# A change to a kernel

A Trainium2 kernel in raw Bass. Each change is traced through the code before it is run; then its result is given, and at the end why.

## The inputs

From the reference program:

~~~python
D_MODEL = 2048
BATCH = 1
SEQ = 256
DEPTH = 1
CONV_DIM = D_MODEL
CONV_WIDTH = 3
GDN_K_HEADS = 16
GDN_V_HEADS = 32
GDN_K_DIM = D_MODEL // GDN_K_HEADS
GDN_V_DIM = D_MODEL // GDN_V_HEADS
GDN_QK_WIDTH = GDN_K_HEADS * GDN_K_DIM
GDN_V_WIDTH = GDN_V_HEADS * GDN_V_DIM
GDN_CONV_WIDTH = 4
GDN_CHUNK = 64
FOX_HEADS = 16
FOX_DIM = D_MODEL // FOX_HEADS
FOX_WIDTH = FOX_HEADS * FOX_DIM
Q_BLOCK = 128
D_FF = 4 * D_MODEL
LN_EPS = 1e-5
NORM_EPS = 1e-6
DEEPNORM_ALPHA = (2 * DEPTH) ** 0.25
DEEPNORM_BETA = (8 * DEPTH) ** -0.25
SPLIT_SIZES = (CONV_DIM, CONV_DIM, CONV_DIM,
               GDN_QK_WIDTH, GDN_QK_WIDTH, GDN_V_WIDTH, GDN_V_WIDTH,
               GDN_V_HEADS, GDN_V_HEADS,
               FOX_WIDTH, FOX_WIDTH, FOX_WIDTH, FOX_HEADS,
               D_MODEL, D_MODEL, D_MODEL)
IN_WIDTH = sum(SPLIT_SIZES)
kernel_name = 'hybrid_conv_gdn_fox_gated_merge_deepnorm_adaln'
~~~

The reference program's inputs, by name, type and shape:

~~~text
x: float32 [1, 256, 2048]
c: float32 [1, 2048]
w_ada: float32 [1, 2048, 12288]
b_ada: float32 [1, 12288]
w_in: float32 [1, 2048, 26704]
conv_w: float32 [1, 3, 2048]
gdn_conv_w: float32 [1, 4, 6144]
gdn_a_log: float32 [1, 32]
gdn_dt_bias: float32 [1, 32]
gdn_norm_w: float32 [1, 64]
fox_f_bias: float32 [1, 16]
w_branch_a: float32 [1, 2048, 2048]
w_branch_b: float32 [1, 2048, 2048]
w_branch_c: float32 [1, 2048, 2048]
w_o: float32 [1, 2048, 2048]
ln1_g: float32 [1, 2048]
ln1_b: float32 [1, 2048]
w_ff1: float32 [1, 2048, 8192]
w_ff2: float32 [1, 8192, 2048]
ln2_g: float32 [1, 2048]
ln2_b: float32 [1, 2048]
~~~

## The kernel

This version passes the check below. Parts that the changes do not touch are left out, as marked.

~~~python
import concourse.bass as bass
from concourse import mybir
from contextlib import ExitStack
import math
F32 = mybir.dt.float32
F32R = mybir.dt.float32r
ALU = mybir.AluOpType
ACT = mybir.ActivationFunctionType
P = 128
S = 256
MT = S // P
D = 2048
KT = D // P
NC = 512
NCH = D // NC
BPC = NC // P
UK = 2
UPJ = KT // UK
RAWS = 4
PARTS = 4
LEAD = 3
U2 = 4
DFF = 4 * D
VH = 32
DV = D // VH
FH = 16
KPC = BPC
VPC = NC // DV
QH = MT * VPC // KPC
BK = 16
NBK = P // BK
LEVELS = (4, 5)
TAPS_A, TAPS_G = 3, 4
LN_EPS, NORM_EPS = 1e-5, 1e-6
LOG_TERMS = 8
ALPHA = 2.0 ** 0.25
BIG = 1e30
NMOD = 6 * NCH
NMOD_FIRST = 2 * NCH
OFF_CB, OFF_CC, OFF_CH = 0, D, 2 * D
OFF_GQ, OFF_GK, OFF_GV, OFF_GZ = 3 * D, 4 * D, 5 * D, 6 * D
OFF_BA = 7 * D
OFF_FQ = 7 * D + 2 * VH
OFF_FK, OFF_FV, OFF_F = OFF_FQ + D, OFF_FQ + 2 * D, OFF_FQ + 3 * D
OFF_MA = OFF_F + FH
NSM = 2 * VH + FH
MAIN_JOBS = (OFF_GQ, OFF_GK, OFF_GV, OFF_GZ, OFF_FQ, OFF_FK, OFF_FV, OFF_CC, OFF_CH, OFF_CB)
J_GQ, J_GK, J_GV, J_GZ, J_FQ, J_FK, J_FV, J_CC, J_CH, J_CB = range(10)
MAIN_UNITS = len(MAIN_JOBS) * UPJ
MODS = (NMOD - NMOD_FIRST) // NCH
MAIN_RAW = MAIN_UNITS + MODS * UPJ
MOD_AFTER = (5, 7, 9, 11, 13, 15, 18, 21, 24, 45, 46, 47, 48, 49, 50, 51,
             52, 53, 54, 55, 57, 59, 60, 61, 66, 67, 69, 70, 72, 74, 75, 76)
R_MAIN = NMOD_FIRST * UPJ
R_MERGE = R_MAIN + NCH * MAIN_RAW
R_OUT = R_MERGE + 3 * NCH * 2 * UPJ
R_FF = R_OUT + NCH * UPJ
J_MERGE = NCH * len(MAIN_JOBS)
J_OUT = J_MERGE + 3 * NCH * 2
J_FF = J_OUT + NCH
FFQ = DFF // D
FF_JOBS = 2 * NCH
MOD_BANK = (0, 3, 3, 0)
AT_LAST, AT_SSQ, AT_GV, AT_KK, AT_LOW = 2, 46, 52, (56, 59), 62
AT_TOK, AT_BLOCKS, AT_MOD0, AT_INVERSE, AT_FQ = 67, 67, 70, 75, 82
AT_W, AT_D = (86, 91), (88, 93)
AT_Y, AT_Z, AT_X, AT_O = (95, 102), (96, 103), (98, 105), (99, 106)
AT_KS, AT_FK = 100, 108
AT_SCORES, AT_YB, AT_PROB, AT_YC, AT_CC, AT_CH, AT_MOD3 = 114, 122, 132, 136, 139, 146, 155
SLOTS = 2 * MAIN_UNITS
def mod_after(u):
    return MOD_AFTER.index(u) if u in MOD_AFTER else None
def raw_place(u):
    return u + sum(mod_after(v) is not None for v in range(min(u, MAIN_UNITS)))
def plain_place(u):
    return u
class Signal:
    def __init__(self, sem, per):
        self.sem, self.per, self.made = sem, per, 0
    def value(self, i, k):
        return i * self.per + k
class Order:
    def __init__(self, eng, sem):
        self.eng, self.sem, self.base, self.i, self.pad, self.n, self.last = eng, sem, 0, 0, 0, 0, None
    def begin(self, i, pad):
        self.i, self.pad, self.n, self.last = i, pad, 0, None
    def do(self, ins, sig=None, k=None):
        if sig is None:
            self.n += 1
            ins.then_inc(self.sem, 1)
            self.last = (self.sem, self.i * self.pad + (self.base + self.n))
        else:
            sig.made += 1
            ins.then_inc(sig.sem, 1)
            self.last = (sig.sem, sig.value(self.i, k))
    def do_count(self, ins, sem, value):
        ins.then_inc(sem, 1)
        self.last = (sem, value)
    def after(self):
        if self.last is not None:
            self.eng.wait_ge(self.last[0], self.last[1])
            self.last = None
    def end(self, passes=1):
        assert self.n <= self.pad, (self.n, self.pad)
        self.after()
        if self.n:
            self.eng.wait_ge(self.sem, self.i * self.pad + (self.base + self.n))
        if self.pad > self.n:
            self.eng.sem_inc(self.sem, self.pad - self.n)
        self.base += passes * self.pad
        self.i = 0
def layer_program(nc, x, c, w_ada, b_ada, w_in, conv_w, gdn_conv_w, gdn_a_log, gdn_dt_bias,
# ... lines 113 to 115 left out
    with ctx:
        base = (nc.sbuf_base + 31) // 32 * 32
        top = [0]
        def sb(name, shape, dt=F32, at=None):
            size = (4 * math.prod(shape[1:]) + 31) // 32 * 32
            if at is None:
                at = top[0]
                top[0] += size
            assert base + at + size <= nc.sbuf_usable_end, (name, at, size, nc.sbuf_usable_end)
            return nc.alloc_sbuf_tensor_at(name, shape, dt, offset=base + at)
        def flat(t):
            return t[:, :, :].rearrange("p a b -> p (a b)")
# ... lines 128 to 133 left out
        QC = sb("QC", [P, BPC, S])
        KC = sb("KC", [P, BPC, S])
        VC = sb("VC", [P, BPC, S])
        FV = VC[:, :, :].rearrange("p (m b) s -> p m (b s)", m=MT)
        SZ = sb("SZ", [P, MT, NC])
        ktok = sb("ktok", [P, MT, NC])
        vtok = sb("vtok", [P, MT, NC])
        FQ = sb("FQ", [P, BPC, S])
        FK = sb("FK", [P, BPC, S])
        at0 = top[0]
        KB = sb("KB", [P, KPC, QH, P])
        IT = sb("IT", [P, KPC, QH, P])
        TT = sb("TT", [P, KPC, QH, P])
        W_b = sb("W_b", [P, 2, QH, P])
# ... lines 148 to 152 left out
        W_a = sb("W_a", [P, 2, QH, P], at=y_at + 8 * KT * S + last_y)
        T = [(T_a, T_b)[h // 2][:, h % 2, :, :] for h in range(KPC)]
        W = [(W_a, W_b)[h // 2][:, h % 2, :, :] for h in range(KPC)]
        VB = [VC[:, h, :].rearrange("p (t r c) -> p t r c", t=MT, r=2) for h in range(KPC)]
        YN = [FK[:, h, 0:P] for h in range(KPC)]
        VN = [[T[h][:, t, :] for h in range(KPC)] for t in range(MT)]
        VS = [T[h][:, 2, :] for h in range(KPC)]
        ST = [T[h][:, 3, :] for h in range(KPC)]
        O1 = [W[h][:, 0, :] for h in range(KPC)]
        blocks = W_b[:, 0, 0:2, :].rearrange("p a (b c) -> p (a b) c", c=BK)
        inverse = W_b[:, 0, 2:4, :].rearrange("p a (b c) -> p (a b) c", c=BK)
        outer = W_b[:, 1, 0:2, :].rearrange("p a (b c) -> p (a b) c", c=BK)
        ident = sb("ident", [P, P])
        ones = sb("ones", [P, P])
        upper = sb("upper", [P, P])
        level_mask = sb("level_mask", [P, len(LEVELS), P])
        strict = sb("strict", [P, BK, BK])
        eye = sb("eye", [P, BK, BK])
        beta_b = sb("beta_b", [P, NCH, BK])
        causal_big = sb("causal_big", [P, P])
        mod = sb("mod", [P, 6 * KT])
        bada = sb("bada", [P, 6 * KT])
        c_act = sb("c_act", [P, KT])
        lnc_at = top[0]
# ... lines 177 to 190 left out
        stage = sb("stage", [P, MT, NC])
        beta_T = sb("beta_T", [P, MT, P], at=top[0] - 4 * MT * NC)
        decay_T = sb("decay_T", [P, MT, P], at=top[0] - 4 * MT * NC + 4 * MT * P)
        SC = sb("SC", [P, KPC, 3 * P], at=at0)
        BI = sb("BI", [P, KPC, 3 * P], at=at0 + 4 * KPC * 3 * P)
        PT = sb("PT", [P, KPC, 3 * P], at=at0 + 8 * KPC * 3 * P)
# ... lines 197 to 224 left out
        low_d = nc.dram_tensor("low_d", (KPC * QH, NBK, BK, BK), F32)
        inverse_d = nc.dram_tensor("inverse_d", (KPC * QH, NBK, BK, BK), F32)
        beta_d = nc.dram_tensor("beta_d", (MT, VH, P), F32)
        decay_d = nc.dram_tensor("decay_d", (MT, VH, P), F32)
        acc = [ctx.enter_context(nc.psum_tensor(f"acc{p}", [P, MT, NC], F32)) for p in range(2)]
        bank = [ctx.enter_context(nc.psum_tensor(f"bank{p}", [P, NC], F32)) for p in range(4)]
        def signal(name, per=1):
            return Signal(ctx.enter_context(nc.semaphore(name)), per)
# ... lines 233 to 236 left out
        own = {n: ctx.enter_context(nc.semaphore(f"{n}_order")) for n in ("act", "dve", "pool")}
        met = {n: signal(f"{n}_met") for n in ("pe", "act", "dve", "pool")}
        c_in, x_in, p_in, g_in, ws_in, ln_in, stored, slots_granted, beta_out, beta_in, decay_out = (
            signal(n) for n in ("c_in", "x_in", "p_in", "g_in", "ws_in", "ln_in", "stored", "slots_granted",
                                "beta_out", "beta_in", "decay_out"))
        low_out, inv_in = (signal(n, 16 * NBK) for n in ("low_out", "inv_in"))
        low_in, inv_out = (signal(n, 16) for n in ("low_in", "inv_out"))
        decay_in = signal("decay_in", 16 * MT)
        N = {}
        for name, per in dict(
                ident_made=1, masks_made=1, c_turned_in=1, c_made=1, x_turned=1, x_copied=1, rows_turned=1, rows_in=1,
                macc_first=1, mcol_first=1, mod_first=1, u_even=1, u_odd=1,
                u_hi_made=1, u_lo_made=1, small_done=1, small_in=1, small_neg=1, small_exp=1, small_sp=1, logs_made=1,
# ... lines 250 to 273 left out
        def meet(eng, me, n, order=None):
            if order is not None:
                order.after()
            eng.sem_inc(met[me].sem, 1)
            for other in met:
                if other != me:
                    eng.wait_ge(met[other].sem, n)
        def second_halves(t, l):
            return t.rearrange("p q (b h c) -> p q b h c", h=2, c=1 << l)[:, :, :, 1, :]
        def change(h, l):
            return bank[h][:, 0:QH * P // 2].rearrange("p (q b c) -> p q b c", q=QH, c=1 << l)
        def r_cols(at, r):
            return slice(at + r * DV, at + (r + 1) * DV)
        def head(h):
            return slice(h * P, (h + 1) * P)
        def u2(g, which):
            t = u2_ring[:, g % U2, :]
            return t.rearrange("p (a b) -> p a b", a=2) if which == 2 else t[:, which * S:(which + 1) * S]
        def job_wait(eng, j):
            eng.wait_ge(units_used.sem, j * UPJ + (PARTS + UPJ))
        @block.sync
        def _(sp):
            def load(r, rl, src, k0, col):
                if not isinstance(col, int):
                    col = sp.snap(col)
                if not isinstance(k0, int):
                    k0 = sp.snap(k0)
                sp.wait_ge(raw_free.sem, r + 1)
                sp.sem_inc(slots_granted.sem, 1)
                sp.dma_start(raw[:, rl % RAWS, :, :], src[:, bass.ds(k0, UK), bass.ds(col, NC)]
                             ).then_inc(raw_ready[rl % RAWS].sem, 16)
# ... lines 305 to 340 left out
        def _(pool):
# ... lines 342 to 344 left out
            o.do(g.memset(ident[:, :], 0.0))
            o.after()
            o.do(g.affine_select(out=ident[:, :], in_=ident[:, :], compare_op=ALU.not_equal, fill=1.0, base=0,
                                 pattern=[[-1, P]], channel_multiplier=1), N["ident_made"], 1)
            for t, v in ((ones, 1.0), (upper, 1.0)):
                o.do(g.memset(t[:, :], v))
            o.do(g.memset(strict[:, :, :], 1.0))
            o.do(g.memset(eye[:, :, :], 0.0))
            o.do(g.memset(level_mask[:, :, :], 0.0))
            o.do(g.memset(causal_big[:, :], 0.0))
            for n, v in enumerate((NORM_EPS, -0.5 * math.log(P), LN_EPS)):
                o.do(g.memset(eps_b[:, n:n + 1], v))
            o.after()
            def keep(t, pattern, start, cm, fill=0.0, op=ALU.is_ge):
                o.do(g.affine_select(out=t, in_=t, compare_op=op, fill=fill, base=start, pattern=pattern,
                                     channel_multiplier=cm))
                o.after()
            keep(upper[:, :], [[1, P]], 0, -1)
            keep(strict[:, :, :], [[-1, BK], [1, BK]], -1, 0)
            keep(eye[:, :, :], [[-1, BK], [1, BK]], 0, 0, 1.0, ALU.not_equal)
            keep(causal_big[:, :], [[-1, P]], 0, 1, BIG)
            for n, l in enumerate(LEVELS):
                s = 1 << l
                v = level_mask[:, n, :].rearrange("p (b h c) -> p b h c", h=2, c=s)[:, :, 0, :]
                o.do(g.memset(v, -1.0))
                o.after()
# ... lines 371 to 374 left out
            for i in range(NCH):
                o.begin(i, 40)
                def wait(name, k):
                    pool.wait_ge(N[name].sem, N[name].value(i, k))
                for h in range(KPC):
                    wait("low_made", h + 1)
# ... lines 381 to 406 left out
        def _(act):
            o = Order(act, own["act"])
            a = nc.scalar
            def activate(dst, src, func, name=None, k=None, **kw):
                o.do(a.activation(dst, src, func, **kw), N[name] if name else None, k)
            def hi_unit(n, u, r, rl):
                act.wait_ge(raw_ready[rl % RAWS].sem, r)
                act.wait_ge(units_used.sem, n + 1)
                a.activation(w_hi[:, u % PARTS, :, :], raw[:, rl % RAWS, :, :], ACT.Copy).then_inc(hi_ready.sem, 1)
            def slots(i, units, unit0, raws, raw0, place, count):
                def one():
                    s = count[0]
                    count[0] += 1
                    if s % 2 and s // 2 < units:
                        u = s // 2 + LEAD
                        rl = place(u)
                        hi_unit(i * units + (unit0 + u), u, i * (16 * raws // RAWS) + 16 * ((raw0 + rl) // RAWS + 1), rl)
                def go_on(times=1):
                    for _ in range(times):
                        one()
                return go_on
# ... lines 428 to 430 left out
            for n, src in enumerate((ln1_g, ln1_b)):
                act.dma_start(rows[KT * (n + 1):KT * (n + 2), 4, :], src[0].rearrange("(r p) -> r p", p=P)).then_inc(p_in.sem, 16)
            taps_rows = gdn_conv_w[0].rearrange("w (r p) -> (w r) p", p=P)
            for h in range(2):
                act.dma_start(rows[0:96, 1 + h, :], taps_rows[96 * h:96 * h + 96, :]).then_inc(p_in.sem, 16)
            act.dma_start(rows[0:TAPS_A * KT, 3, :], conv_w[0].rearrange("w (r p) -> (w r) p", p=P)).then_inc(p_in.sem, 16)
            for at, n, src in ((0, VH, gdn_a_log), (VH, VH, gdn_dt_bias), (2 * VH, FH, fox_f_bias)):
                act.dma_start(gpar[:, at:at + n], src[0].partition_broadcast(P)).then_inc(g_in.sem, 16)
            act.dma_start(norm_w[:, :], gdn_norm_w[0].partition_broadcast(P)).then_inc(g_in.sem, 16)
            act.dma_start(ws[:, :, 0:2 * VH], w_in_t[:, :, OFF_BA:OFF_BA + 2 * VH]).then_inc(ws_in.sem, 16)
# ... lines 441 to 455 left out
            def make_hi(g):
                act.wait_ge(N["u_odd"].sem, g + 1)
                act.wait_ge(N["u_even"].sem, g + 1)
                activate(u_hi[:, 2 * g:2 * g + 2, :], uT[:, 2 * g:2 * g + 2, :], ACT.Copy, "u_hi_made", g + 1)
# ... lines 460 to 490 left out
            activate(heads[:, 4, :, :], heads[:, 4, :, :], ACT.Exp, "heads_made", 1)
            act.wait_ge(beta_out.sem, 16)
            for h in range(KPC):
                for t in range(MT):
                    src = beta_d[t, :, :].rearrange("(i h r) (b c) -> h r b i c", i=NCH, r=2, c=BK)[h]
                    src = src.rearrange("r b i c -> (r b) i c")
                    at = (h * MT + t) * 2 * NBK
                    act.dma_start(beta_b[at:at + 2 * NBK, :, :], src).then_inc(beta_in.sem, 16)
            act.wait_ge(decay_out.sem, 16)
            o.end()
            for i in range(NCH):
                o.begin(i, 90)
                count = [0]
                next_slot = slots(i, MAIN_UNITS, 0, MAIN_RAW, R_MAIN, raw_place, count)
                def wait(name, k):
                    act.wait_ge(N[name].sem, N[name].value(i, k))
                def to(slot):
                    while count[0] < slot:
                        next_slot()
                def take_job(i, job, dst, func=ACT.Copy):
                    job_wait(act, i * len(MAIN_JOBS) + job)
                    o.do_count(a.activation(dst, acc[job % 2][:, :, :], func),
                               acc_free[job % 2].sem, i * (len(MAIN_JOBS) // 2) + (job // 2 + 2))
                def take_last(i):
                    act.wait_ge(N["c_turned"].sem, N["c_turned"].value(i, 2))
                    take_job(i, J_CB, stage[:, :, :])
                def tap_copies(k, dst):
                    wait("turned", k + 1)
                    wait("cur_made", 1)
                    for b in range(BPC):
                        activate(dst[:, b, :], bank[2 * (k % 2) + b // 2][:, (b % 2) * S:(b % 2 + 1) * S], ACT.Copy,
                                 *(("tap_made", k + 1) if b == BPC - 1 else ()), scale=cur_cwg[:, k, TAPS_G - 1, b:b + 1])
                def silu(k, dst):
                    wait("conv_made", k + 1)
                    activate(dst[:, :, :], dst[:, :, :], ACT.Silu, "silu_made", k + 1)
                if i:
                    act.wait_ge(N["yc_done"].sem, i)
                for t in range(MT):
                    src = decay_d[t, i * VPC:(i + 1) * VPC, :].rearrange("(h r) c -> h (r c)", r=2)
                    act.dma_start(IT[:, :, 2 * t:2 * t + 2, :].rearrange("p h r c -> p h (r c)"),
                                  src.partition_broadcast(P)).then_inc(decay_in.sem, 16)
                if i:
                    to(1)
                    take_last(i - 1)
                    act.wait_ge(N["c_turned"].sem, N["c_turned"].value(i - 1, 3))
                to(KT)
                take_job(i, J_GQ, stage[:, :, :])
# ... lines 538 to 563 left out
                def decays(n):
                    for h in (2 * n, 2 * n + 1):
                        wait("d_made", h + 1)
                        activate(IT[:, h, :, :], IT[:, h, :, :], ACT.Exp, "decay_made", h + 1)
# ... lines 568 to 573 left out
                for b in range(NBK):
                    bs = slice(b * BK, (b + 1) * BK)
                    act.dma_start(low_d[:, b, :, :].rearrange("q s c -> s q c"),
                                  KB[bs, :, :, bs].rearrange("s h q c -> s (h q) c")).then_inc(low_out.sem, 16)
                to(AT_LOW + 3)
                silu(2, VC)
                to(AT_BLOCKS - 1)
                act.wait_ge(low_out.sem, low_out.value(i, 16 * NBK))
                act.dma_start(blocks, low_d[:, :, :, :].rearrange("q b s c -> (q b) s c")).then_inc(low_in.sem, 16)
                take_job(i, J_GZ, SZ[:, :, :], ACT.Silu)
                to(AT_TOK + 1)
                wait("tok_done", 1)
                for m in range(MT):
                    activate(ktok[:, m, :], bank[m][:, :], ACT.Copy, *(("k_tok_in", 1) if m else ()))
                wait("tok_done", 2)
                for m in range(MT):
                    activate(vtok[:, m, :], bank[2 + m][:, :], ACT.Copy, *(("v_tok_in", 1) if m else ()))
                to(AT_INVERSE)
                wait("inv_made", 1)
                act.dma_start(inverse_d[:, :, :, :].rearrange("q b s c -> (q b) s c"), inverse).then_inc(inv_out.sem, 16)
                to(AT_INVERSE + 4)
                act.wait_ge(inv_out.sem, inv_out.value(i, 16))
                wait("tt_zero", 1)
                for b in range(NBK):
                    bs = slice(b * BK, (b + 1) * BK)
                    act.dma_start(TT[bs, :, :, bs].rearrange("s h q c -> s (h q) c"),
                                  inverse_d[:, b, :, :].rearrange("q s c -> s q c")).then_inc(inv_in.sem, 16)
                to((J_FQ + 1) * KT)
                wait("turned", 3)
                take_job(i, J_FQ, stage[:, :, :])
                to(AT_FQ + 1)
                wait("f_turned", 1)
                for h in range(2):
                    activate(FQ[:, 2 * h:2 * h + 2, :].rearrange("p a b -> p (a b)"), bank[h][:, :], ACT.Copy,
                             *(("f_made", 1) if h else ()))
                for t in range(MT):
                    to(AT_Y[t] + 1)
                    for h in range(KPC):
                        wait("y_done", 4 * t + h + 1)
                        if t == 0:
                            wait("yn_zero", 1)
                        activate(YN[h][0:P // 2, :], bank[h][0:P // 2, 2 * P:3 * P], ACT.Copy, "yn_made", 4 * t + h + 1, scale=-1.0)
# ... lines 616 to 619 left out
                    to(AT_O[t] + 1)
                    if t == 0:
                        for h in range(KPC):
                            wait("in_done", h + 1)
                            activate(ST[h], bank[h][:, 2 * P:3 * P], ACT.Copy, "s_made", h + 1)
                            activate(vtok[:, 0, head(h)], bank[h][:, P:2 * P], ACT.Copy, "o0_made", h + 1)
                        take_job(i, J_FK, stage[:, :, :])
                    else:
                        for h in range(KPC):
                            wait("in_done", KPC + h + 1)
                            for r in range(2):
                                activate(O1[h][:, r_cols(0, r)], bank[h][:, r_cols(0, r)], ACT.Copy,
                                         *(("qs_made", h + 1) if r else ()), scale=cur[:, 1, 1, 2 * h + r:2 * h + r + 1])
# ... lines 633 to 681 left out
            meet(act, "act", 1, o)
            def hi_split(dst, src, name, first):
                for n in range(4):
                    activate(dst[:, 4 * n:4 * n + 4, :], src[:, 4 * n:4 * n + 4, :], ACT.Copy, name, first + n)
# ... lines 686 to 715 left out
            def gate_rows(which, dst):
                for n in range(NCH):
                    act.wait_ge(N["gate_done"].sem, which * NCH + n + 1)
                    activate(dst[:, n * NC:(n + 1) * NC], bank[n][:, :], ACT.Copy, "gate_made", which * NCH + n + 1)
# ... lines 720 to 726 left out
            def ln_scale(which):
                act.wait_ge(N["ln_var"].sem, (which + 1) * MT)
                activate(rstd[:, :], aggr[:, :, 1], ACT.Ln, bias=eps_b[:, 2:3])
                o.after()
                activate(rstd[:, :], rstd[:, :], ACT.Exp, "ln_rstd", which + 1, scale=-0.5)
# ... lines 732 to 734 left out
            def make_hi(g):
                act.wait_ge(N["u2_even"].sem, g + 1)
                act.wait_ge(N["u2_odd"].sem, g + 1)
                activate(u_hi[:, 2 * g:2 * g + 2, :], u2(g, 2), ACT.Copy, "u2_hi", g + 1)
            for i in range(FFQ):
# ... lines 740 to 758 left out
                for j in range(NCH):
# ... lines 760 to 762 left out
                    if j:
                        act.wait_ge(N["h_turned"].sem, N["h_turned"].value(i, j))
                    o.do_count(a.activation(stage[:, :, :], acc[j % 2][:, :, :], ACT.Relu),
                               acc_free[j % 2].sem, i * (FF_JOBS // 2) + ((J_FF + j) // 2 + 2))
                    o.after()
                    activate(stage[:, :, :], stage[:, :, :], ACT.Square, "squared", j + 1)
                    next_slot(3)
                    act.wait_ge(N["h_turned"].sem, N["h_turned"].value(i, j + 1))
                    for h in range(2):
                        activate(z_hi[:, 4 * j + 2 * h:4 * j + 2 * h + 2, :],
# ... lines 773 to 784 left out
        def _(dve):
            o = Order(dve, own["dve"])
            v = nc.vector
            def tt(dst, in0, in1, op, name=None, k=None):
                o.do(v.tensor_tensor(dst, in0, in1, op), N[name] if name else None, k)
            def ts(dst, in0, s1, s2, op0, op1=ALU.bypass, name=None, k=None):
                o.do(v.tensor_scalar(dst, in0, s1, s2, op0, op1), N[name] if name else None, k)
            def stt(dst, in0, scalar, in1, op0, op1, name=None, k=None):
                o.do(v.scalar_tensor_tensor(dst, in0, scalar, in1, op0, op1), N[name] if name else None, k)
            def copy(dst, src, name=None, k=None):
                o.do(v.tensor_copy(dst, src), N[name] if name else None, k)
            def lo_unit(n, u, rl):
                dve.wait_ge(hi_ready.sem, n + 1)
                dve.wait_ge(units_used.sem, n + 1)
                v.tensor_tensor(w_lo[:, u % PARTS, :, :], raw[:, rl % RAWS, :, :], w_hi[:, u % PARTS, :, :],
                                ALU.subtract).then_inc(lo_ready.sem, 1)
                dve.wait_ge(lo_ready.sem, n + 1)
                dve.sem_inc(raw_free.sem, 1)
            def mod_unit(m, r, rl, into):
                dve.wait_ge(raw_ready[rl % RAWS].sem, r)
                for q in range(UK):
                    k = UK * m + q
                    src = raw[:, rl % RAWS, q, :]
                    o.after()
                    if k == 0:
                        ts(into, src, c_act[:, 0:1], None, ALU.mult)
                    else:
                        stt(into, src, c_act[:, k:k + 1], into, ALU.mult, ALU.add)
                o.after()
                dve.sem_inc(raw_free.sem, 1)
            def slots(i, units, unit0, raws, raw0, place, count):
                def one():
                    s = count[0]
                    count[0] += 1
                    if s % 2 and s // 2 < units:
# ... lines 820 to 823 left out
                        if m is not None:
                            n = m // UPJ
                            if m % UPJ == 0 and (i or n >= 2):
                                dve.wait_ge(N["mcol_done"].sem, N["mcol_done"].value(i, n - 1))
                            rl += 1
                            mod_unit(m % UPJ, i * (16 * raws // RAWS) + 16 * ((raw0 + rl) // RAWS + 1), rl, macc[:, n % 2, :])
                            if m % UPJ == UPJ - 1:
                                dve.sem_inc(N["macc_ready"].sem, 1)
                def go_on(times=1):
                    for _ in range(times):
                        one()
# ... lines 835 to 854 left out
            def make_lo(g):
                dve.wait_ge(N["u_hi_made"].sem, g + 1)
                tt(u_lo[:, 2 * g:2 * g + 2, :], uT[:, 2 * g:2 * g + 2, :], u_hi[:, 2 * g:2 * g + 2, :], ALU.subtract, "u_lo_made", g + 1)
# ... lines 858 to 868 left out
            def both(t):
                return t.unsqueeze(1).broadcast_to([P, MT, t.shape[1]])
# ... lines 871 to 906 left out
            for i in range(NCH):
# ... lines 908 to 910 left out
                def wait(name, k):
                    dve.wait_ge(N[name].sem, N[name].value(i, k))
                def taps(dst, srcs, w, ntap, sig_name, sig_k, between=0, first=0):
                    for n in range(first, ntap):
                        o.after()
                        for b in range(BPC):
                            tap = ntap - 1 - n
                            last = n == ntap - 1 and b == BPC - 1
                            args = (sig_name, sig_k) if last else (None, None)
                            if n == 0:
                                ts(dst[:, b, :], srcs(b), w(b, tap), None, ALU.mult, name=args[0], k=args[1])
                            else:
                                stt(dst[:, b, n:S], srcs(b)[:, 0:S - n], w(b, tap), dst[:, b, n:S], ALU.mult, ALU.add, *args)
                        next_slot(between)
                def mod_columns(n):
                    wait("mcol_done", n + 1)
                    at = i * (MODS * BPC) + (NMOD_FIRST + n) * BPC
                    tt(mod[:, bass.ds(at, BPC)], bank[MOD_BANK[n]][:, 0:BPC], bada[:, bass.ds(at, BPC)], ALU.add, "mod_made", n + 1)
                def halves(n):
                    return lambda b: bank[n + b // 2][:, (b % 2) * S:(b % 2 + 1) * S]
                def make_ya(i, count):
                    dve.wait_ge(N["c_turned"].sem, N["c_turned"].value(i, 3))
                    for h in range(2):
                        tt(yT[0][:, bass.ds(i * BPC + 2 * h, 2), :].rearrange("p a b -> p (a b)"),
                           FK[:, 2 * h:2 * h + 2, :].rearrange("p a b -> p (a b)"), bank[h][:, :], ALU.mult,
                           *(("ya_made", count) if h else ()))
                def to(slot):
                    while count[0] < slot:
                        next_slot()
# ... lines 940 to 951 left out
                def over_heads(h, lo):
                    a = bank[2 + h % 2][:, lo:lo + MT * P].rearrange("p (t c) -> p t c", t=MT)
                    return a.unsqueeze(2).broadcast_to([P, MT, 2, P])
                def over_q(t, h):
                    return t[:, h, :, :].rearrange("p (t r) c -> p t r c", r=2)
                def low(h):
                    wait("kk_done", h + 1)
                    wait("decay_made", h + 1)
                    tt(over_q(KB, h), over_heads(h, 0), over_q(IT, h), ALU.mult)
                    o.after()
                    tt(over_q(IT, h), over_heads(h, MT * P), over_q(IT, h), ALU.mult, "low_made", h + 1)
                def convolve(k, between):
                    wait("tap_made", k + 1)
                    taps((QC, KC, VC)[k], halves(2 * (k % 2)), lambda b, tap: cur_cwg[:, k, tap, b:b + 1], TAPS_G, "conv_made", k + 1,
                         between, 1)
# ... lines 967 to 969 left out
                convolve(1, 1)
                dve.wait_ge(decay_in.sem, decay_in.value(i, 16 * MT))
                for h in range(KPC):
                    next_slot()
# ... lines 974 to 982 left out
                for n in range(2):
                    to(AT_KK[n] + 1)
                    low(2 * n)
                    low(2 * n + 1)
                convolve(2, 0)
                to(AT_BLOCKS)
                dve.wait_ge(low_in.sem, low_in.value(i, 16))
                dve.wait_ge(beta_in.sem, 16 * KPC * MT)
                tt(blocks, blocks, beta_b[:, bass.ds(i, 1), :].broadcast_to([P, BK, BK]), ALU.mult)
                o.after()
                tt(inverse, blocks, strict[:, :, :], ALU.mult)
                o.after()
                tt(inverse, inverse, eye[:, :, :], ALU.add)
                for j in range(1, BK - 1):
                    shape = [P, j, BK - 1 - j]
                    o.after()
                    tt(outer[:, 0:j, j + 1:BK], inverse[:, 0:j, j:j + 1].broadcast_to(shape),
                       blocks[:, j:j + 1, j + 1:BK].broadcast_to(shape), ALU.mult)
                    o.after()
                    tt(inverse[:, 0:j, j + 1:BK], inverse[:, 0:j, j + 1:BK], outer[:, 0:j, j + 1:BK], ALU.add,
                       *(("inv_made", 1) if j == BK - 2 else ()))
                    if j % 3 == 0:
                        next_slot()
                to(AT_MOD0 + 1)
                mod_columns(0)
                to(AT_FQ)
                def turn_inverse(n):
                    for c, dst in enumerate((T_a, T_b)):
                        o.do(v.transpose(dst[:, :, :, :].rearrange("p h q c -> p (h q c)"),
                                         TT[:, 2 * c:2 * c + 2, :, :].rearrange("p h q c -> p (h q c)")), N["t_turned"], 2 * n + c + 1)
                dve.wait_ge(inv_in.sem, inv_in.value(i, 16 * NBK))
                turn_inverse(0)
                for n, l in enumerate(LEVELS):
# ... lines 1016 to 1021 left out
                                level_mask[:, n, :], ALU.mult, ALU.mult, *(("w_made", 4 * n + h + 1) if q == QH - 1 else ()))
                    to(AT_D[n] + 1)
                    for h in range(KPC):
                        wait("d_done", 4 * n + h + 1)
                        dst = second_halves(TT[:, h, :, :], l)
                        tt(dst, dst, change(h, l), ALU.add, "tt_made", 4 * n + h + 1)
                    if n == 0:
                        o.after()
                        turn_inverse(1)
                low_rows = slice(P // 2, P)
                for t in range(MT):
                    to(AT_Z[t] + 1)
                    for h in range(KPC):
                        wait("z_done", 4 * t + h + 1)
                        for r in range(2):
# ... lines 1037 to 1178 left out
            def ln_statistics(which):
                for m in range(MT):
                    o.do(v.bn_aggr(aggr[:, m, :], stats[:, m, :, :].rearrange("p a b -> p (a b)")), N["ln_var"], which * MT + m + 1)
                dve.wait_ge(N["ln_rstd"].sem, which + 1)
# ... lines 1183 to 1187 left out
            def make_lo(g):
                dve.wait_ge(N["u2_hi"].sem, g + 1)
                tt(u_lo[:, 2 * g:2 * g + 2, :], u2(g, 2), u_hi[:, 2 * g:2 * g + 2, :], ALU.subtract, "u2_lo", g + 1)
            for i in range(FFQ):
# ... lines 1192 to 1219 left out
                for j in range(NCH):
# ... lines 1221 to 1223 left out
                    next_slot()
                    dve.wait_ge(N["h_hi"].sem, N["h_hi"].value(i, j + 1))
                    for h in range(2):
                        tt(z_lo[:, 4 * j + 2 * h:4 * j + 2 * h + 2, :].rearrange("p a b -> p (a b)"), bank[2 * (j % 2) + h][:, :],
# ... lines 1228 to 1252 left out
        def _(pe):
            t_ = nc.tensor
            def mm(dst, lhsT, rhs, start=True, stop=True):
                return t_.matmul(dst, lhsT, rhs, start=start, stop=stop)
            def turn(dst, src):
                return t_.transpose(dst, src, ident[:, :])
            def k_tile(n, u, q, dst, j, left):
# ... lines 1260 to 1273 left out
            def slots(i, units, unit0, count, left):
                def one():
                    s = count[0]
                    count[0] += 1
                    if s < 2 * units:
                        job = s // KT
                        k_tile(i * units + (unit0 + s // 2), s // 2, s % 2, job % 2,
                               i * (units // UPJ // 2) + (unit0 // UPJ + job) // 2 + 1, left(job, s))
                def go_on(times=1):
                    for _ in range(times):
                        one()
                return go_on
# ... lines 1286 to 1333 left out
            for i in range(NCH):
                count = [0]
                next_slot = slots(i, MAIN_UNITS, 0, count, lambda job, s: (u_hi, u_lo))
                def wait(name, k):
                    pe.wait_ge(N[name].sem, N[name].value(i, k))
                def wait_taken(i, job):
                    pe.wait_ge(acc_free[job % 2].sem, i * (len(MAIN_JOBS) // 2) + (job // 2 + 2))
                def turn_stage(b0, name, k):
                    for b in range(BPC):
                        for m in range(MT):
                            last = turn(bank[b0 + b // 2][:, (b % 2) * S + m * P:(b % 2) * S + (m + 1) * P],
                                        stage[:, m, b * P:(b + 1) * P])
                    last.then_inc(N[name].sem, 1)
                def mod_columns(n):
                    wait("macc_ready", n + 1)
                    for b in range(BPC):
                        last = mm(bank[MOD_BANK[n]][:, b:b + 1], macc[:, n % 2, b * P:(b + 1) * P], ones[:, 0:1])
                    last.then_inc(N["mcol_done"].sem, 1)
                def to(slot):
                    assert count[0] <= slot, (count[0], slot)
                    next_slot(slot - count[0])
                def turn_last(i):
                    wait_taken(i, J_CB)
                    pe.wait_ge(N["mod_made"].sem, N["mod_made"].value(i, 4))
                    turn_stage(0, "c_turned", 3)
                if i:
# ... lines 1360 to 1427 left out
                            last = mm(change(h, l)[:, q], W[h][:, q, :], second_halves(TT[:, h, :, :], l)[:, q])
                        last.then_inc(N["d_done"].sem, 1)
                def solve(t):
                    to(AT_Y[t])
                    for h in range(KPC):
                        if t == 0:
                            wait("tt_made", KPC + h + 1)
                            wait("vb_made", h + 1)
                        else:
                            wait("r1_made", h + 1)
                        for r in range(2):
                            last = mm(bank[h][:, r_cols(2 * P, r)], TT[:, h, 2 * t + r, :], VB[h][:, t, r, :])
                        last.then_inc(N["y_done"].sem, 1)
# ... lines 1441 to 1452 left out
                def within(t, h):
                    wait("vn_made", 4 * t + h + 1)
                    if t == 0:
                        wait("it_masked", h + 1)
                    else:
                        mm(bank[h][:, 0:P], QC[:, h, P:2 * P], ST[h])
                    for r in range(2):
                        last = mm(bank[h][:, r_cols(P, r)], IT[:, h, 2 * t + r, :], VN[t][h][:, r_cols(0, r)])
                    last.then_inc(N["in_done"].sem, 1)
# ... lines 1462 to 1476 left out
                to(AT_FK)
                wait_taken(i, J_FK)
                wait("o1_made", KPC)
                turn_stage(2, "f_turned", 2)
# ... lines 1481 to 1535 left out
                    def merge_left(job, s):
                        if job == 0:
                            return u_hi, u_lo
                        if s % 4 == 0:
                            pe.wait_ge(N["y_lo"].sem, 4 * b + (s - KT) // 4 + 1)
                        return z_hi, z_lo
# ... lines 1542 to 1553 left out
            def gate_rows(which, at):
                for n in range(NCH):
                    if which:
                        pe.wait_ge(N["gate_made"].sem, NCH)
                    for b in range(BPC):
                        k = at + n * BPC + b
                        last = mm(bank[n][:, b * P:(b + 1) * P], mod[:, k:k + 1].broadcast_to([P, P]), ident[:, :])
                    last.then_inc(N["gate_done"].sem, 1)
# ... lines 1562 to 1570 left out
            def turn_xhat(k):
                pe.wait_ge(N["xhat_made"].sem, k // BPC + 1)
                if k >= 4:
                    pe.wait_ge(N["u2_odd" if k % 2 else "u2_even"].sem, k // 2 - 1)
                for m in range(MT):
                    last = turn(bank[k % 4][:, m * P:(m + 1) * P], x1[:, m, k * P:(k + 1) * P])
                last.then_inc(N["xhat_turned"].sem, 1)
            for k in range(6):
                turn_xhat(k)
            for i in range(FFQ):
                count = [0]
                def ff_left(job, s):
                    if i == 0 and job == 0 and s % 2 == 0:
                        pe.wait_ge(N["u2_lo"].sem, s // 2 + 1)
                    if job < NCH:
                        return u_hi, u_lo
                    if job == NCH and s % 2 == 0:
                        pe.wait_ge(N["h_lo"].sem, N["h_lo"].value(i, (s - NCH * KT) // 2 + 1))
                    return z_hi, z_lo
                next_slot = slots(i, FF_JOBS * UPJ, J_FF * UPJ, count, ff_left)
# ... lines 1591 to 1594 left out
                for j in range(FF_JOBS):
                    while count[0] < (j + 1) * KT:
                        next_slot()
                    if j < NCH:
                        next_slot(2)
                        pe.wait_ge(N["squared"].sem, N["squared"].value(i, j + 1))
                        for b in range(BPC):
                            for m in range(MT):
# ... lines 1603 to 1605 left out
_INPUTS = ["x", "c", "w_ada", "b_ada", "w_in", "conv_w", "gdn_conv_w", "gdn_a_log", "gdn_dt_bias",
           "gdn_norm_w", "fox_f_bias", "w_branch_a", "w_branch_b", "w_branch_c", "w_o", "ln1_g", "ln1_b",
           "w_ff1", "w_ff2", "ln2_g", "ln2_b"]
def kernel(**inputs):
    import numpy as np
    import concourse.bacc as bacc
    from concourse.bass_utils import run_bass_kernel_spmd
    nc = bacc.Bacc("TRN2", target_bir_lowering=False, num_devices=1)
    arrays, args = {}, []
    for name in _INPUTS:
        arrays[f"in_{name}"] = np.ascontiguousarray(inputs[name])
        args.append(nc.dram_tensor(f"in_{name}", arrays[f"in_{name}"].shape, F32, kind="ExternalInput").ap())
    out = nc.dram_tensor("out_dram", (1, S, D), F32, kind="ExternalOutput").ap()
    layer_program(nc, *args, out)
    return run_bass_kernel_spmd(nc, [arrays], core_ids=[0]).results[0]["out_dram"]
~~~

## The check

Each version is built for the chip and then run in the instruction-level simulator with its race detector on. The run must end, and the outputs must be finite and agree with the reference within bounds. A version can fail by a data race, a semaphore race, a deadlock, NaN or inf, wrong values, a read of memory that it has not written, or a refusal by the build. The simulator fills memory that was never written with NaN and refuses most reads of bytes that still belong to an earlier tile.

## Change 1, to the kernel above

~~~diff
--- before.py
+++ after.py
@@ -27,9 +27,11 @@
 KPC = BPC
 VPC = NC // DV
 QH = MT * VPC // KPC
-BK = 16
+BK = 32
 NBK = P // BK
-LEVELS = (4, 5)
+HALVES = 2
+ROWS = BK // HALVES
+LEVELS = (5,)
 TAPS_A, TAPS_G = 3, 4
 LN_EPS, NORM_EPS = 1e-5, 1e-6
 LOG_TERMS = 8
@@ -62,11 +64,11 @@
 FF_JOBS = 2 * NCH
 MOD_BANK = (0, 3, 3, 0)
 AT_LAST, AT_SSQ, AT_GV, AT_KK, AT_LOW = 2, 46, 52, (56, 59), 62
-AT_TOK, AT_BLOCKS, AT_MOD0, AT_INVERSE, AT_FQ = 67, 67, 70, 75, 82
-AT_W, AT_D = (86, 91), (88, 93)
-AT_Y, AT_Z, AT_X, AT_O = (95, 102), (96, 103), (98, 105), (99, 106)
-AT_KS, AT_FK = 100, 108
-AT_SCORES, AT_YB, AT_PROB, AT_YC, AT_CC, AT_CH, AT_MOD3 = 114, 122, 132, 136, 139, 146, 155
+AT_TOK, AT_BLOCKS, AT_MOD0, AT_INVERSE, AT_FQ = 67, 67, 70, 84, 82
+AT_W, AT_D = (94,), (96,)
+AT_Y, AT_Z, AT_X, AT_O = (101, 108), (102, 109), (104, 111), (105, 112)
+AT_KS, AT_FK = 106, 114
+AT_SCORES, AT_YB, AT_PROB, AT_YC, AT_CC, AT_CH, AT_MOD3 = 120, 128, 137, 141, 143, 147, 155
 SLOTS = 2 * MAIN_UNITS
 def mod_after(u):
     return MOD_AFTER.index(u) if u in MOD_AFTER else None
@@ -159,15 +161,15 @@
         VS = [T[h][:, 2, :] for h in range(KPC)]
         ST = [T[h][:, 3, :] for h in range(KPC)]
         O1 = [W[h][:, 0, :] for h in range(KPC)]
-        blocks = W_b[:, 0, 0:2, :].rearrange("p a (b c) -> p (a b) c", c=BK)
-        inverse = W_b[:, 0, 2:4, :].rearrange("p a (b c) -> p (a b) c", c=BK)
-        outer = W_b[:, 1, 0:2, :].rearrange("p a (b c) -> p (a b) c", c=BK)
+        blocks = W_a[:, :, :, :].rearrange("p a q (b c) -> p (a q b) c", c=BK)
+        inverse = W_b[:, 0, :, :].rearrange("p q (b c) -> p (q b) c", c=BK)
+        outer = W_b[:, 1, :, :].rearrange("p q (b c) -> p (q b) c", c=BK)
+        halves_at = [slice(n * P // HALVES, (n + 1) * P // HALVES) for n in range(HALVES)]
         ident = sb("ident", [P, P])
         ones = sb("ones", [P, P])
         upper = sb("upper", [P, P])
         level_mask = sb("level_mask", [P, len(LEVELS), P])
-        strict = sb("strict", [P, BK, BK])
-        eye = sb("eye", [P, BK, BK])
+        eye = sb("eye", [P, ROWS, BK])
         beta_b = sb("beta_b", [P, NCH, BK])
         causal_big = sb("causal_big", [P, P])
         mod = sb("mod", [P, 6 * KT])
@@ -240,7 +242,7 @@
             signal(n) for n in ("c_in", "x_in", "p_in", "g_in", "ws_in", "ln_in", "stored", "slots_granted",
                                 "beta_out", "beta_in", "decay_out"))
         low_out, inv_in = (signal(n, 16 * NBK) for n in ("low_out", "inv_in"))
-        low_in, inv_out = (signal(n, 16) for n in ("low_in", "inv_out"))
+        low_in, inv_out = (signal(n, 16 * HALVES) for n in ("low_in", "inv_out"))
         decay_in = signal("decay_in", 16 * MT)
         N = {}
         for name, per in dict(
@@ -348,7 +350,6 @@
                                  pattern=[[-1, P]], channel_multiplier=1), N["ident_made"], 1)
             for t, v in ((ones, 1.0), (upper, 1.0)):
                 o.do(g.memset(t[:, :], v))
-            o.do(g.memset(strict[:, :, :], 1.0))
             o.do(g.memset(eye[:, :, :], 0.0))
             o.do(g.memset(level_mask[:, :, :], 0.0))
             o.do(g.memset(causal_big[:, :], 0.0))
@@ -360,8 +361,8 @@
                                      channel_multiplier=cm))
                 o.after()
             keep(upper[:, :], [[1, P]], 0, -1)
-            keep(strict[:, :, :], [[-1, BK], [1, BK]], -1, 0)
-            keep(eye[:, :, :], [[-1, BK], [1, BK]], 0, 0, 1.0, ALU.not_equal)
+            for n, at in enumerate(halves_at):
+                keep(eye[at, :, :], [[-HALVES, ROWS], [1, BK]], -n, 0, 1.0, ALU.not_equal)
             keep(causal_big[:, :], [[-1, P]], 0, 1, BIG)
             for n, l in enumerate(LEVELS):
                 s = 1 << l
@@ -494,8 +495,9 @@
                 for t in range(MT):
                     src = beta_d[t, :, :].rearrange("(i h r) (b c) -> h r b i c", i=NCH, r=2, c=BK)[h]
                     src = src.rearrange("r b i c -> (r b) i c")
-                    at = (h * MT + t) * 2 * NBK
-                    act.dma_start(beta_b[at:at + 2 * NBK, :, :], src).then_inc(beta_in.sem, 16)
+                    for n in range(HALVES):
+                        at = n * P // HALVES + (h * MT + t) * 2 * NBK
+                        act.dma_start(beta_b[at:at + 2 * NBK, :, :], src).then_inc(beta_in.sem, 16)
             act.wait_ge(decay_out.sem, 16)
             o.end()
             for i in range(NCH):
@@ -579,7 +581,8 @@
                 silu(2, VC)
                 to(AT_BLOCKS - 1)
                 act.wait_ge(low_out.sem, low_out.value(i, 16 * NBK))
-                act.dma_start(blocks, low_d[:, :, :, :].rearrange("q b s c -> (q b) s c")).then_inc(low_in.sem, 16)
+                for at in halves_at:
+                    act.dma_start(blocks[at], low_d[:, :, :, :].rearrange("q b s c -> (q b) s c")).then_inc(low_in.sem, 16)
                 take_job(i, J_GZ, SZ[:, :, :], ACT.Silu)
                 to(AT_TOK + 1)
                 wait("tok_done", 1)
@@ -588,16 +591,6 @@
                 wait("tok_done", 2)
                 for m in range(MT):
                     activate(vtok[:, m, :], bank[2 + m][:, :], ACT.Copy, *(("v_tok_in", 1) if m else ()))
-                to(AT_INVERSE)
-                wait("inv_made", 1)
-                act.dma_start(inverse_d[:, :, :, :].rearrange("q b s c -> (q b) s c"), inverse).then_inc(inv_out.sem, 16)
-                to(AT_INVERSE + 4)
-                act.wait_ge(inv_out.sem, inv_out.value(i, 16))
-                wait("tt_zero", 1)
-                for b in range(NBK):
-                    bs = slice(b * BK, (b + 1) * BK)
-                    act.dma_start(TT[bs, :, :, bs].rearrange("s h q c -> s (h q) c"),
-                                  inverse_d[:, b, :, :].rearrange("q s c -> s q c")).then_inc(inv_in.sem, 16)
                 to((J_FQ + 1) * KT)
                 wait("turned", 3)
                 take_job(i, J_FQ, stage[:, :, :])
@@ -606,6 +599,20 @@
                 for h in range(2):
                     activate(FQ[:, 2 * h:2 * h + 2, :].rearrange("p a b -> p (a b)"), bank[h][:, :], ACT.Copy,
                              *(("f_made", 1) if h else ()))
+                to(AT_INVERSE)
+                wait("inv_made", 1)
+                for n, at in enumerate(halves_at):
+                    dst = inverse_d[:, :, :, :].rearrange("q b (s n) c -> n (q b) s c", n=HALVES)[n]
+                    act.dma_start(dst, inverse[at]).then_inc(inv_out.sem, 16)
+                to(AT_INVERSE + 4)
+                act.wait_ge(inv_out.sem, inv_out.value(i, 16 * HALVES))
+                wait("tt_zero", 1)
+                for b in range(NBK):
+                    bs = slice(b * BK, (b + 1) * BK)
+                    act.dma_start(TT[bs, :, :, bs].rearrange("s h q c -> s (h q) c"),
+                                  inverse_d[:, b, :, :].rearrange("q s c -> s q c")).then_inc(inv_in.sem, 16)
+                to((J_FK + 1) * KT + 1)
+                take_job(i, J_FK, stage[:, :, :])
                 for t in range(MT):
                     to(AT_Y[t] + 1)
                     for h in range(KPC):
@@ -623,7 +630,6 @@
                             wait("in_done", h + 1)
                             activate(ST[h], bank[h][:, 2 * P:3 * P], ACT.Copy, "s_made", h + 1)
                             activate(vtok[:, 0, head(h)], bank[h][:, P:2 * P], ACT.Copy, "o0_made", h + 1)
-                        take_job(i, J_FK, stage[:, :, :])
                     else:
                         for h in range(KPC):
                             wait("in_done", KPC + h + 1)
@@ -986,26 +992,25 @@
                     low(2 * n + 1)
                 convolve(2, 0)
                 to(AT_BLOCKS)
-                dve.wait_ge(low_in.sem, low_in.value(i, 16))
-                dve.wait_ge(beta_in.sem, 16 * KPC * MT)
+                dve.wait_ge(low_in.sem, low_in.value(i, 16 * HALVES))
+                dve.wait_ge(beta_in.sem, 16 * KPC * MT * HALVES)
                 tt(blocks, blocks, beta_b[:, bass.ds(i, 1), :].broadcast_to([P, BK, BK]), ALU.mult)
                 o.after()
-                tt(inverse, blocks, strict[:, :, :], ALU.mult)
-                o.after()
-                tt(inverse, inverse, eye[:, :, :], ALU.add)
-                for j in range(1, BK - 1):
-                    shape = [P, j, BK - 1 - j]
+                copy(inverse, eye[:, :, :])
+                for j in range(BK - 1):
+                    n = j // HALVES + 1
+                    shape = [P, n, BK - 1 - j]
                     o.after()
-                    tt(outer[:, 0:j, j + 1:BK], inverse[:, 0:j, j:j + 1].broadcast_to(shape),
+                    tt(outer[:, 0:n, j + 1:BK], inverse[:, 0:n, j:j + 1].broadcast_to(shape),
                        blocks[:, j:j + 1, j + 1:BK].broadcast_to(shape), ALU.mult)
                     o.after()
-                    tt(inverse[:, 0:j, j + 1:BK], inverse[:, 0:j, j + 1:BK], outer[:, 0:j, j + 1:BK], ALU.add,
+                    tt(inverse[:, 0:n, j + 1:BK], inverse[:, 0:n, j + 1:BK], outer[:, 0:n, j + 1:BK], ALU.add,
                        *(("inv_made", 1) if j == BK - 2 else ()))
-                    if j % 3 == 0:
+                    if j % 2:
                         next_slot()
-                to(AT_MOD0 + 1)
-                mod_columns(0)
-                to(AT_FQ)
+                        if count[0] == AT_MOD0 + 1:
+                            mod_columns(0)
+                to(AT_W[0] - 2)
                 def turn_inverse(n):
                     for c, dst in enumerate((T_a, T_b)):
                         o.do(v.transpose(dst[:, :, :, :].rearrange("p h q c -> p (h q c)"),
@@ -1025,9 +1030,6 @@
                         wait("d_done", 4 * n + h + 1)
                         dst = second_halves(TT[:, h, :, :], l)
                         tt(dst, dst, change(h, l), ALU.add, "tt_made", 4 * n + h + 1)
-                    if n == 0:
-                        o.after()
-                        turn_inverse(1)
                 low_rows = slice(P // 2, P)
                 for t in range(MT):
                     to(AT_Z[t] + 1)
@@ -1431,7 +1433,7 @@
                     to(AT_Y[t])
                     for h in range(KPC):
                         if t == 0:
-                            wait("tt_made", KPC + h + 1)
+                            wait("tt_made", (len(LEVELS) - 1) * KPC + h + 1)
                             wait("vb_made", h + 1)
                         else:
                             wait("r1_made", h + 1)
~~~

### Trace

1. Hunks in order.
   - `BK` becomes 32, so `NBK` is 4. `HALVES`=2, `ROWS`=16 and `LEVELS`=(5,) are set.
   - The `AT_*` slots move.
   - `blocks` moves to `W_a`; `inverse` and `outer` take the two halves of `W_b`; `halves_at` is new.
   - `strict` goes, `eye` becomes [P,16,32], and `beta_b` and `level_mask` resize.
   - `low_in` and `inv_out` count 32 per pass.
   - Pool builds `eye` per half.
   - ACT loads `beta_b` and `blocks` twice, stores `inverse` in two DMAs after FQ, and takes FK earlier.
   - DVE has a new elimination loop, `mod_columns(0)` inside it, and no second `turn_inverse`.
   - PE's `tt_made` index follows `len(LEVELS)`.

2. Shapes. `QH` = 2·8/4 = 4. `W_a` is [P,2,4,128], so `blocks` is 2·4·4 = 32 rows of 32. `W_b[:,0]` gives 16 rows of 32, and `outer` the same. The number of 32×32 blocks is `KPC*QH*NBK` = 64 = P/2, so partitions 0–63 and 64–127 each hold every block. SBUF per partition changes by −1024 (`strict`), +1024 (`eye`), −512 (`level_mask`) and +256 (`beta_b`), so it shrinks.

3. Is `eye` right for interleaved rows? `pattern=[[-HALVES, ROWS],[1, BK]]` with base `-n` fills 1.0 where c = 2s+n. Slot s of half n is therefore row 2s+n, and both halves are memset first. The store `"q b (s n) c -> n (q b) s c"` at `[n]` has shape [64,16,32] and puts slot s at row 2s+n. The two agree.

4. The loop by hand.
   - Step j=0: n=1, width 31. Half 0 has row 0 with `inverse[0,0]`=1 and takes `blocks[0,1:]`. Half 1 has row 1, column 0 = 0, and adds zero.
   - Step j=7: n=4, rows 0–7, all needed.
   - Step j=30: n=16, width 1, rows 0–31; row 31 has a zero in column 30.
   - The old start `blocks*strict + eye` is reproduced, since row j receives `blocks[j, j+1:]` at step j through its unit diagonal. `inv_made` is raised once, at j = 30.

5. `beta_b`. Row base is n·64 + (h·2+t)·8, with (r b) giving 8 rows. `low_d` row (q b) is h·16 + t·8 + r·4 + b, which is the same. The 16 DMAs give 256, and the wait is `16 * KPC * MT * HALVES` = 256. `low_in` has two DMAs and waits for the full 32; `inv_out` likewise. The Trainium skill warns that only a full count of shared DMA increments shows that the data landed, and both waits are for the full total.

6. Could `blocks` in `W_a` meet another user? `W_a` is placed in the yT area (the lines giving `last_y` are left out). The blocks DMA is now at slot 66 rather than a first use near 86. Chunk i−1 users include PE's `W[h]` reads and the `O1` accesses. ACT passes `yc_done` ≥ i at the start of chunk i, and the DMA also follows `low_out`, whose KB values come from DVE's later work. Within the chunk, DVE overwrites `W_a` (`w_made`) after its own last read of `blocks`. `W_b` is overwritten after `inv_in`, which ACT issues after `inv_out`. In the last chunk, its part of yT would be written after these slots.

7. Does `mod_columns(0)` inside the loop drop a wait? Count is 67 at entry. Odd j steps give 68, 69, 70 and, at j=7, 71 = `AT_MOD0 + 1`, so it runs exactly once. Its `tt` replaces `o.last`, so step 8 waits `mod_made` and not the step-7 add into `inverse`. The `mod_made` instruction comes after that add on the Vector queue. The Trainium skill gives that queue as strict FIFO and reports that one intervening DVE op removes the stale read. The completed later instruction therefore covers the add.

8. Can the moved ACT work deadlock?
   - DVE reaches `inv_made` at count 82 (15 odd steps), having emitted lo up to u = 40+3 = 43. ACT emits hi u=43 at s=81, before its `f_turned` wait at count 83.
   - PE at 82 needs units up to 40 (hi and lo at s=75), FQ taken, and any wait on `mod_made`, all available.
   - ACT at 84 emits u=44, which needs unit 40 used (slots 80–81): done before PE's 82.
   - ACT at 88 emits up to u=46. PE can then reach 94, the last unit needed being 46.
   - ACT goes on to 97 (u=50 needs unit 46, slots 92–93). DVE's `to(92)` needs u=48: supplied.

9. FK's earlier take. `job_wait` needs 5·8+12 = 52, which means 48 units, that is PE slot 95. PE stops at 94 for W, which needs DVE's transposes after `inv_in`, already issued by ACT. PE then runs 94 and 95 and stops at 96. `stage` still held FQ until `f_turned` 1, for which ACT waited. The next printed reader of `stage` is PE at 114, after `wait_taken(i, J_FK)`. Job 7 uses acc[1] from slot 112, after the take.

10. Later slots. PE's printed `to` order is 82, 94, 96, 101, 102, 104, 105, 106, 108, 109, 111, 112, 114, 120, monotone against `assert count[0] <= slot`. ACT `to(102)` emits u=53 at s=101, which needs unit 49 (slots 98–99); PE is free to reach 101 first. DVE's `to(103)` needs u=53: met. CC at 143 is turned before job 9 starts at 144; CH at 147 is after its end at 144.

11. Levels. `turn_inverse(0)` transposes 32×32 blocks, which now are exactly the inverted blocks. Level 5 joins two into 64. PE's final wait is `(len(LEVELS)-1)*KPC + h + 1` = h+1, which DVE makes in the single level.

12. Counts that depend on omitted lines. DVE's own-order count rises by 33 in the loop (63 against 30 instructions) and falls by about 12 in the removed level; the DVE pad in `o.begin` is left out. The `per` values of `w_made`, `d_done`, `tt_made` and `t_turned` are also left out. A literal there would stall chunk 1. No printed line shows either fault.

13. Weighing. Arithmetic, semaphore totals, slot order and reuse all close. The riskiest new access is the DMA into `W_a` at slot 66, closed by `act.wait_ge(N["yc_done"].sem, i)` and the `low_out` chain. What remains is the unseen pad (a build refusal) and the unseen signal sizes (a deadlock). The forecast is a pass, with moderate confidence.

Verdict before the run: it passes the check (chance of passing: 70 in 100).

### Result

The version passed the check. It also gave the right result on a Trainium2 chip.

## Why change 1 passed

A near version deadlocked:

~~~text
DeadlockException: Deadlock detected!
simulate(): machine quiescent with 13 timeline(s) still parked — deadlock:
  Core 0: PE waits for DVE, DVE waits for PE.
  The program has branches, so an instruction said to be still to come may never run.
  Core 0: PE is stuck at I-13822 (EventSemaphore, just before kernel.py:1258): tt_made (Sem190) is 4 and must be >= 5. DVE I-8191 (TensorTensor, kernel.py:795) would add 1, but comes 587 instructions after I-7233, where DVE is stuck; 11 more instructions would add to it.
[cut]
~~~

From that version to this one:

~~~diff
--- before.py
+++ after.py
@@ -1434,5 +1434,5 @@
                     for h in range(KPC):
                         if t == 0:
-                            wait("tt_made", KPC + h + 1)
+                            wait("tt_made", (len(LEVELS) - 1) * KPC + h + 1)
                             wait("vb_made", h + 1)
                         else:
~~~

The easiest place to break was the last `tt_made` wait in `solve`. `LEVELS = (5,)` leaves one level, so `"tt_made", 4 * n + h + 1` runs only with n = 0 and raises the signal to 1, 2, 3 and 4 in a pass. PE's wait has to name the last level, and `wait("tt_made", (len(LEVELS) - 1) * KPC + h + 1)` now gives h + 1, that is 1 to 4.

The near version kept `KPC + h + 1`, which is 5 for h = 0 in the first pass. Its message says exactly this: `tt_made` "is 4 and must be >= 5". Twelve increments remain in all (I-8191 and "11 more"), four for each of the three later passes, but the first is 587 instructions beyond the place where DVE is stuck. That place is likely a wait that needs the `y_done` and `z_done` steps which PE has not reached; the printed part of the message does not name the semaphore. In the two-level kernel 5 was correct, since n = 1 made 5 to 8.

The rule comes from the code and the message: a wait must not ask for more than its producer can make before it needs the waiter. The different reach of the `inverse` halves also holds: n = j // 2 + 1 slots in each half cover every row up to j.

The trace in hindsight. The forecast was right. Step 11 decided it: it recomputed the final wait as h+1 against the four increments of the single level. No conclusion of a step is false, but step 10 calls PE's `to` order printed, while of those calls only `to(AT_Y[t])` and `to(AT_FK)` stand in the printed lines; the others are read off the `AT_*` values. Step 13 ranked the DMA into `W_a` as the riskiest access and did not name the `tt_made` wait there, though step 11 had closed it. Step 6 rested partly on left-out lines (`last_y`, where `yc_done` is raised, the last write of yT), and step 12 left open the DVE pad in `o.begin` and the per-pass sizes of the signals. The pass settles that the pad and the sizes fit, and that no race was detected on `W_a`; the correct result on the chip adds its own evidence.

To carry over. When a change shortens a loop that raises a semaphore, recount the increments of one pass and compare them with every wait that hard-codes the value of the last trip.
